# A change to a kernel

A Trainium2 kernel in raw Bass. Each change is traced through the code before it is run; then its result is given, and at the end why.

## The inputs

From the reference program:

~~~python
D_MODEL = 1024
BATCH = 1
SEQ = 256
DEPTH = 1
MIX_WIDTH = D_MODEL
GMLP_WIDTH = MIX_WIDTH // 2
RWKV_WIDTH = MIX_WIDTH - GMLP_WIDTH
HEAD_DIM = 64
GMLP_HEADS = GMLP_WIDTH // HEAD_DIM
RWKV_HEADS = RWKV_WIDTH // HEAD_DIM
CHUNK = 128
DECAY_LORA = 32
ICLR_LORA = 32
GATE_LORA = 96
RWKV_PROJ = 3 * RWKV_WIDTH + DECAY_LORA + ICLR_LORA + GATE_LORA
IN_WIDTH = 2 * GMLP_WIDTH + RWKV_PROJ
N_GROUPS = 4
EXPERTS_PER_GROUP = 8
N_EXPERTS = N_GROUPS * EXPERTS_PER_GROUP
TOP_K = 2
EXPERT_HIDDEN = 512
MOE_BLOCK = 128
RMS_EPS = 1e-6
LN_EPS = 1e-5
GN_EPS = 64e-5
DEPTH_2 = 2
N_HEADS = 16
HEAD_DIM_2 = D_MODEL // N_HEADS
D_FF = ((8 * D_MODEL // 3 + 127) // 128) * 128
CONV_WIDTH = 3
Q_BLOCK = 128
N_MIXERS = 2
N_MOD = 6
N_SB_LAYERS = (DEPTH_2 + 1) // 2
N_FOX_LAYERS = DEPTH_2 // 2
_drawn_inputs = setup_inputs
def setup_inputs(seed=0):
    out = dict(first_inputs(seed))
    for name, value in second_inputs(seed + 1).items():
        if name != "x":
            out[name + "_2"] = value
    return out
def setup_inputs(seed=0):
    import zlib
    import numpy as np
    out = dict(_drawn_inputs(seed))
    spreads = {}
    factors = {'ada_b': 3.933,
     'norm1_g': 2.835,
     'gmlp_ln_w': 6.356,
     'gmlp_ln_b': 8.0,
     'gmlp_bs': 2.789,
     'rwkv_w2': 5.931,
     'rwkv_k_k': 39.128,
     'rwkv_k_a': 4.669,
     'rwkv_gn_w': 6.802,
     'rwkv_gn_b': 47.864,
     'norm2_g': 3.02,
     'router_group_b': 8.0,
     'router_expert_b': 8.0,
     'g_mix_post_2': 2.745,
     'g_ffn_post_2': 2.895,
     'b_conv_2': 7.998}
    for name, (base, spread) in spreads.items():
        noise = np.random.default_rng([zlib.crc32(name.encode()), seed]).standard_normal(out[name].shape)
        drawn = base * np.exp(spread * noise) if base else spread * noise
        out[name] = __import__('jax').numpy.asarray(drawn.astype(out[name].dtype))
    for name, factor in factors.items():
        out[name] = (out[name] * factor).astype(out[name].dtype)
    return out
~~~

## The kernel

This version passes the check below. Parts that the changes do not touch are left out, as marked.

~~~python
from contextlib import ExitStack
import numpy as np
import concourse.bass as bass
from concourse import mybir
F32 = mybir.dt.float32
I32 = mybir.dt.int32
U32 = mybir.dt.uint32
ALU = mybir.AluOpType
ACT = mybir.ActivationFunctionType
AX = mybir.AxisListType
P = 128
D = 1024
TOK = 256
NT = TOK // P
DC = D // P
HALF = 512
NM = HALF // P
HD = 64
NHR = HALF // HD
CH = 64
NE, HID = 32, 512
NG, EPG = 4, 8
WIN = 64
SLOTS = 2 * TOK
NHA = 16
# ... lines 26 to 59 left out
    def to(self, ins, name):
        self.told[name] = self.told.get(name, 0) + 1
        ins.then_inc(self.named(name), 1)
        self.eng.wait_ge(self.named(name), self.told[name])
# ... lines 64 to 75 left out
def build_program(nc, a):
    with ExitStack() as ctx:
        S = Sems(nc, ctx)
# ... lines 79 to 81 left out
        bank = [psum[:, i, :] for i in range(8)]
# ... lines 83 to 85 left out
        def at(off, *shape):
            n = int(np.prod(shape))
            assert off + n <= AR
            v = arena[:, off:off + n]
            if len(shape) == 1:
                return v
            names = "abcd"[:len(shape)]
            return v.rearrange(f"p ({' '.join(names)}) -> p {' '.join(names)}",
                               **{k: s for k, s in zip(names, shape)})
        x = sb("x", [P, NT, D])
        cols = sb("cols", [P, NCOL])
        ident = sb("ident", [P, P])
        ones = sb("ones", [P, P])
        bones = sb("bones", [P, P])
# ... lines 100 to 121 left out
        mtab = level[0:1, 0, 0:3 * NE + 1].bitcast(I32)
# ... lines 123 to 126 left out
        xn = at(2048, NT, D)
# ... lines 128 to 148 left out
        Mst = at(18944, NM, P)
        DCm = at(19456, NM, P)
        gT, bonus, yaT = at(19968, NM, TOK), at(20992, NM, TOK), at(22016, NM, TOK)
        ybT = at(3072, NM, TOK)
        yv, yd, ysq = at(4096, NM, TOK), at(5120, NM, TOK), at(6144, NM, TOK)
# ... lines 154 to 163 stand in the diff
        ym = at(18432, 512)
        actm = at(22016, 4 * WIN)
        gate2b = at(16896, D)
        gate1b = at(19968, D)
        fgb = at(20992, D)
# ... lines 169 to 175 stand in the diff
        xr, x1T = h2, h2T
        rw_scaled = at(4608, DC, 36)
        lts = at(4096, NT, P)
        spread = at(5120, DC, 2, DC)
        modp = small[:, 0:16].rearrange("p (c s) -> p c s", s=2)
# ... lines 181 to 187 stand in the diff
        oT = at(8192, DC, TOK)
        yt = at(10240, NT, D)
        gmixb, gffnb = at(12288, D), at(13312, D)
        diagd = at(14336, DC, P)
        t1 = at(15360, 2, 2, 384)
# ... lines 193 to 209 left out
        rowsel = ident[:, :].rearrange("p (g r) -> p r g", r=32)[:, 0, :]
# ... lines 211 to 216 left out
        def _(sp):
# ... lines 218 to 230 left out
            load(w_cols(a["w_in"], D + 3 * HALF, 160), 1280)
            load(w_cols(a["w_in"], D + HALF), 4096)
            sp.dma_start(lora[0:64, :], a["lora"]).then_inc(S("lora_in"), 16)
            sp.dma_start(g2s[0:96, :], a["g2"]).then_inc(S("lora_in"), 16)
            load(w_cols(a["w_in"], D), 4096)
            sp.dma_start(lnw, a["ln_w"].partition_broadcast(P)).then_inc(S("ln_in"), 16)
            sp.dma_start(lnb, a["ln_b"].partition_broadcast(P)).then_inc(S("ln_in"), 16)
            load(w_cols(a["w_in"], D + 2 * HALF), 4096)
# ... lines 239 to 243 left out
            for half in range(2):
                sp.dma_start(bsb[64 * half:64 * half + 64, :, :],
                             a["bs"][half].partition_broadcast(64)).then_inc(S("ln_in"), 16)
# ... lines 247 to 259 left out
            def load_matrix(i, e, k):
                at_e = bass.ds(i * 2 + e, 1) if e >= FIRST else slice(e, e + 1)
# ... lines 262 to 286 left out
            for layer in range(2):
# ... lines 288 to 312 left out
                def ffn_group(g, w, n, i):
                    wide = bass.ds(g * 512, w)
# ... lines 315 to 332 left out
        def _(pool):
# ... lines 334 to 339 left out
            nc.gpsimd.memset(ones[:, :], 1.0).then_inc(S("consts"), 1)
            g(nc.gpsimd.memset(ident[:, :], 0.0))
            nc.gpsimd.affine_select(out=ident[:, :], in_=ident[:, :], compare_op=ALU.not_equal, fill=1.0, base=0,
                                    pattern=[[-1, P]], channel_multiplier=1).then_inc(S("consts"), 1)
            def rsqrt_of(n, ts=slice(0, 2)):
# ... lines 345 to 348 left out
            g(nc.gpsimd.affine_select(out=bones[:, 0:64], in_=ones[:, 0:64], compare_op=ALU.is_ge, fill=0.0, base=63,
                                      pattern=[[0, 64]], channel_multiplier=-1))
            nc.gpsimd.affine_select(out=bones[:, 64:128], in_=ones[:, 64:128], compare_op=ALU.is_ge, fill=0.0,
                                    base=-64, pattern=[[0, 64]], channel_multiplier=1).then_inc(S("upper_made"), 1)
            for t_, cmp in ((upper[:, :], ALU.is_gt), (upper_inc[:, :], ALU.is_ge)):
                nc.gpsimd.affine_select(out=t_, in_=ones[:, :], compare_op=cmp, fill=0.0, base=0,
                                        pattern=[[1, P]], channel_multiplier=-1).then_inc(S("upper_made"), 1)
            pool.wait_ge(S("upper_made"), 3)
            nc.gpsimd.tensor_tensor(mask_ar[:, 0, :], bones[:, :], upper[:, :], ALU.mult).then_inc(S("masks_made"), 1)
            nc.gpsimd.tensor_tensor(mask_ar[:, 1, :], bones[:, :], upper_inc[:, :], ALU.mult).then_inc(S("masks_made"), 1)
# ... lines 359 to 362 left out
            for l in range(6):
# ... lines 364 to 367 left out
                g(nc.gpsimd.affine_select(out=v, in_=v, compare_op=ALU.is_ge, fill=0.0, base=-b,
                                          pattern=[[-2 * b, n], [0, b]], channel_multiplier=1))
                g(nc.gpsimd.affine_select(out=v, in_=v, compare_op=ALU.is_ge, fill=0.0, base=2 * b - 1,
                                          pattern=[[2 * b, n], [0, b]], channel_multiplier=-1))
            pool.nop().then_inc(S("levels_made"), 1)
            pool.wait_ge(S("x_in"), 32)
            nc.gpsimd.affine_select(out=wsT, in_=wsT, compare_op=ALU.is_ge, fill=0.0, base=0,
                                    pattern=[[0, NHR], [1, P]], channel_multiplier=-1).then_inc(S("ws_masked"), 1)
            rsqrt_of(2)
            g(nc.gpsimd.memset(own, 1.0))
            g(nc.gpsimd.affine_select(out=own, in_=own, compare_op=ALU.is_ge, fill=0.0, base=0,
                                      pattern=[[-16, DC]], channel_multiplier=1))
            nc.gpsimd.affine_select(out=own, in_=own, compare_op=ALU.is_ge, fill=0.0, base=15,
                                    pattern=[[16, DC]], channel_multiplier=-1).then_inc(S("levels_made"), 1)
            pool.wait_ge(S("xt_ready"), 24)
            for c in range(DC):
                g(nc.gpsimd.tensor_copy(takes[:, c, :].rearrange("p (a b) -> p a b", a=DC),
                                        ident[:, :].rearrange("p (b e) -> p e b", e=DC)[:, c:c + 1, :].broadcast_to([P, DC, 16])))
            pool.nop().then_inc(S("levels_made"), 1)
# ... lines 387 to 394 stand in the diff
            g(nc.gpsimd.memset(fg_bias, 0.0))
            g(nc.gpsimd.memset(neg_lower, -1.0))
            g(nc.gpsimd.memset(keep1, 1.0))
            nc.gpsimd.memset(neg_ones, -1.0)
            nc.gpsimd.memset(neg_ge, NEG)
            g(nc.gpsimd.memset(neg_gt, NEG))
            nc.gpsimd.affine_select(out=neg_lower, in_=neg_lower, compare_op=ALU.is_ge, fill=0.0, base=0,
                                    pattern=[[-1, P]], channel_multiplier=1).then_inc(S("neg_made"), 1)
            nc.gpsimd.affine_select(out=neg_ge, in_=neg_ge, compare_op=ALU.is_ge, fill=0.0, base=0,
                                    pattern=[[-1, P]], channel_multiplier=1).then_inc(S("neg_made"), 1)
            nc.gpsimd.affine_select(out=neg_gt, in_=neg_gt, compare_op=ALU.is_gt, fill=0.0, base=0,
                                    pattern=[[1, P]], channel_multiplier=-1).then_inc(S("neg_made"), 1)
        @block.tensor
        def _(pe):
# ... lines 409 to 446 left out
            for u in range(4):
                for cc in range(2):
                    for t in range(NT):
                        last = nc.tensor.transpose(bank[1 + u][:, (2 * cc + t) * P:(2 * cc + t + 1) * P],
                                                   xn[:, t, (2 * u + cc) * P:(2 * u + cc + 1) * P], ident[:, :])
# ... lines 452 to 471 left out
            def features(w, half):
                b = unit_bank()
                for mi in range(2):
                    m = 2 * half + mi
# ... lines 476 to 480 left out
            def low_rank(k, b):
                rs = (slice(0, 32), slice(32, 64), slice(0, 96))[k]
# ... lines 483 to 492 left out
            def head_sums(src, half, b, name):
                mm(b[:, 0:512], bones[:, :], src[:, 2 * half:2 * half + 2, :], start=True, stop=True).then_inc(S(name), 1)
# ... lines 495 to 690 left out
            for half in range(2):
                mm(bank[1 + half][:, :], bones[:, :], yv[:, 2 * half:2 * half + 2, :], start=True, stop=True)\
                    .then_inc(S("gn_mean"), 1)
            pe.wait_ge(S("router_in"), 32)
            for c in range(DC):
                last = mm(bank[7][:, 64:100], modc[:, 0, 24 + c:25 + c].broadcast_to([P, P]), rw[:, c, :],
# ... lines 697 to 699 left out
            for half in range(2):
                mm(bank[3 + half][:, :], bones[:, :], ysq[:, 2 * half:2 * half + 2, :], start=True, stop=True)\
                    .then_inc(S("gn_var"), 1)
            def rows(src, n, b0, freed=None):
# ... lines 704 to 706 left out
                for k in range(2):
                    mm(bank[b0 + k][:, :], ones[:, :], src[:, 4 * k:4 * k + 4, :], start=True, stop=True)\
                        .then_inc(S("rows_done"), 1)
            ws = []
            for n in range(2):
                ws.append(take()[:, 0:4096].rearrange("p (c n) -> p c n", c=DC))
                if n == 0:
                    before = fresh[0]
            for n in range(2):
                for t in range(NT):
                    for c in range(4):
                        last = mm(bank[[1, 5][t] + n][:, :], yaT[:, c, t * P:(t + 1) * P], ws[n][:, c, :],
                                  start=(c == 0), stop=False)
                        if before and c == 0 and n == 0 and t == 0:
# ... lines 721 to 733 left out
            for k in range(4):
# ... lines 735 to 737 left out
                for c in range(4):
                    last = nc.tensor.transpose(bank[(3, 4, 1, 2)[k]][:, c * P:(c + 1) * P],
                                               x[:, t, (4 * n + c) * P:(4 * n + c + 1) * P], ident[:, :])
# ... lines 741 to 755 left out
            for t in range(NT):
                last = nc.tensor.transpose(bank[6][:, 64 * t:64 * t + 36], lts[0:36, t, :], ident[0:36, 0:36])
# ... lines 758 to 761 left out
            mm(bank[6][:, 0:NE], upper[:, :], oh[:, 0], start=True, stop=True).then_inc(S("slot_freed"), 1)
            mm(bank[6][:, NE:2 * NE], ones[:, :], oh[:, 0], start=True, stop=False)
            mm(bank[6][:, NE:2 * NE], upper[:, :], oh[:, 1], start=False, stop=True)
            mm(bank[6][:, 2 * NE:3 * NE], ones[:, :], oh[:, 0], start=True, stop=False)
            mm(bank[6][:, 2 * NE:3 * NE], ones[:, :], oh[:, 1], start=False, stop=True).then_inc(S("pos_done"), 1)
# ... lines 767 to 772 left out
            for c in range(4):
                if c == 2:
                    pe.wait_ge(S("rows_copied"), 4)
                pe.wait_ge(S("perm_ready"), 1)
                gather(c, 0)
# ... lines 778 to 790 stand in the diff
                gather(c, 1).then_inc(S("xs_done"), 1)
            moe_n0 = st_pe.n
# ... lines 793 to 807 stand in the diff
                        o = slice(64 * half, 64 * half + 64)
                        ins = mm(bank[b][o, 0:n], lhsT, w[:, half * n:(half + 1) * n], start=first, stop=last,
                                 tile_position=(0, 64 * half))
                    return ins
                for k, (name, free_sem) in enumerate((("gate_done", "silu_done"), ("up_done", "act_done"))):
                    w = slots(k, DC)
                    if k == 0:
                        pe.wait_ge(S("xw_ready"), done)
                    pe.wait_ge(S(free_sem), done)
                    for c in range(DC):
                        last = product(1 + k, xw[:, c, :], w(c), 256, c == 0, c == DC - 1)
# ... lines 819 to 835 stand in the diff
                        last.then_inc(S(frees[2]), 1)
                last.then_inc(S("down_done"), 1)
            def expert(i, e):
                def entry(n):
                    return mtab[0:1, bass.ds(i * 2 + n, 1)] if e >= FIRST else mtab[0:1, n:n + 1]
                extra = pe.value_load(entry(NE + e), min_val=0, max_val=3)
                before = pe.value_load(entry(2 * NE + e), min_val=1, max_val=4 * NE)
                def slots(k, chunks):
# ... lines 844 to 852 left out
                with pe.If(extra > 0):
                    with pe.Fori(0, extra, 1) as w:
                        window(slots, before + w, None)
                window(slots, before + extra,
                       ["wide_freed" if 3 * e + k <= 3 * MR and (3 * e + k) % MR in (0, 7) else "slot_freed"
                        for k in range(3)])
            gathered()
            for e in range(FIRST):
                expert(0, e)
            with pe.Fori(0, (NE - FIRST) // 2, 1) as i:
                for e in range(FIRST, FIRST + 2):
# ... lines 864 to 888 stand in the diff
                n = turns[0]
                for t in range(NT):
                    pe.wait_ge(S("xn_ready"), 2 * (n - 1) + t)
                    for u in range(4):
                        if t == 1 and u == 2:
# ... lines 894 to 896 left out
                        for cc in range(2):
                            last = nc.tensor.transpose(bank[1 + u][:, (2 * cc + t) * P:(2 * cc + t + 1) * P],
                                                       yt[:, t, (2 * u + cc) * P:(2 * u + cc + 1) * P], ident[:, :])
# ... lines 900 to 907 left out
            for layer in range(2):
                h_n = turn_again()
                L8 = 4 * layer
                for q in range(4):
                    w = take()[:, 0:4096].rearrange("p (c n) -> p c n", c=DC)
                    for half in range(2):
                        u = 2 * q + half
                        if u >= 6:
                            pe.wait_ge(S("q_copied"), L8 + u - 5)
                        for mi in range(2):
                            m = 2 * half + mi
# ... lines 919 to 951 left out
                def scores(m):
# ... lines 953 to 955 left out
                    rows_of = [slice(64 * hh, 64 * hh + 64) for hh in range(2)]
                    if layer == 0:
                        for z, hs in zip(zs, rows_of):
                            mm(z[:, 0:256], KT[hs, m, 0:P], QT[hs, m, :], start=True, stop=False, skip_group_check=True)
                            last = mm(z[:, 256:384], KT[hs, m, P:TOK], QT[hs, m, P:TOK], start=False, stop=False,
                                      skip_group_check=True)
                    else:
                        for z, hs in zip(zs, rows_of):
                            mm(z[:, 0:128], QT[hs, m, 0:P], KT[hs, m, 0:P], start=True, stop=False, skip_group_check=True)
                        for z, hs in zip(zs, rows_of):
                            mm(z[:, 128:384], QT[hs, m, P:TOK], KT[hs, m, :], start=False, stop=False,
                               skip_group_check=True)
                        for hh, z in enumerate(zs):
                            hs, h = slice(64 * hh, 64 * hh + NHA), 64 * hh + 2 * m + hh
                            last = mm(z[:, 0:384], ident[hs, h:h + 1].broadcast_to([NHA, P]), cum3[hs, :], start=False,
                                      stop=True, skip_group_check=True)
                    last.then_inc(S("z_done"), 1)
                def suffix_sums(m):
                    pe.wait_ge(S("sp_ready"), m + 1)
                    for hh in range(2):
# ... lines 976 to 978 left out
                        last = mm(z[:, 128:256], neg_ones, s_[:, 256:384], start=False, stop=True,
                                  skip_group_check=True)
# ... lines 981 to 988 left out
                def output(m):
# ... lines 990 to 996 left out
                    for hh in range(2):
                        h = 2 * m + hh
                        o = bank[7][64 * hh:64 * hh + 64, TOK * (m % 2):TOK * (m % 2) + TOK]
                        mm(o, Vd[:, 0, h * HD:(h + 1) * HD], pt[:, hh, 0:256], start=True, stop=False,
                           skip_group_check=True)
                        last = mm(o[:, P:TOK], Vd[:, 1, h * HD:(h + 1) * HD], pt[:, hh, 256:384], start=False, stop=True,
                                  skip_group_check=True)
# ... lines 1004 to 1034 left out
                w, before = [], None
                for n in range(2):
                    w.append(take()[:, 0:4096].rearrange("p (c n) -> p c n", c=DC))
                    if n == 0:
                        before = fresh[0]
# ... lines 1040 to 1132 left out
                pe.nop().then_inc(S("slot_freed"), 1)
        @block.vector
        def _(dve):
# ... lines 1136 to 1178 left out
            def shifted(u):
                b = bank[1 + u % 4]
                dve.wait_ge(S("shift_ready"), 2 * u + 2)
                for mi in range(2):
                    if u:
                        i, m = (u - 1) // 2, 2 * ((u - 1) % 2) + mi
                        dst, mu = (kT, rT, vT)[i][:, m, :], col("mu_rkv", (4, 0, 8)[i] + m)
                        rows_ = P
                    else:
                        dst, rows_ = (xwa, xg)[mi], (64, 96)[mi]
# ... lines 1189 to 1235 left out
            for half in range(2):
                dve.wait_ge(S("bonus_sums"), half + 1)
# ... lines 1238 to 1284 left out
            def state_of(c):
                for m in range(NM):
                    d(V.tensor_scalar(DCm[:, m, :], bones[:, :], dend[:, m, c:c + 1], None, ALU.mult))
                dve.wait_ge(S("ds_done"), c + 1)
                ds = bank[2].rearrange("p (m v) -> p m v", m=NM)
                if c > 0:
                    d(V.tensor_tensor(Mst, Mst, ds, ALU.add))
                    ds = Mst
                d.to(V.tensor_tensor(Mst, ds, DCm, ALU.mult), "state_ready")
# ... lines 1294 to 1296 left out
            def inverse(T, between=()):
                for l in range(6):
# ... lines 1299 to 1305 left out
                    for g in range(2):
                        n = T * 12 + l * 2 + g
                        xs = Xi[:, 4 * g:4 * g + 4, :]
                        if l == 0:
                            dve.wait_ge(S("p_ready"), n + 1)
                            d.to(V.tensor_tensor(xs, Pm[:, g], b4(ident[:, :]), ALU.add), "x_ready")
# ... lines 1312 to 1315 left out
                    for g in range(2):
# ... lines 1317 to 1319 left out
                        d.to(V.tensor_tensor(xt, xt if l else b4(ident[:, :]),
# ... lines 1321 to 1340 left out
            for half in range(2):
                hs = slice(2 * half, 2 * half + 2)
                dve.wait_ge(S("gn_mean"), half + 1)
                d(V.scalar_tensor_tensor(out=yd[:, hs], in0=bank[1 + half].rearrange("p (m t) -> p m t", m=2),
                                         scalar=-1.0 / HD, in1=yv[:, hs], op0=ALU.mult, op1=ALU.add))
                d.to(V.tensor_tensor(ysq[:, hs], yd[:, hs], yd[:, hs], ALU.mult), "ysq_ready")
# ... lines 1347 to 1351 left out
            d.to(V.tensor_tensor(ybT, yd, gT, ALU.mult), "yb_ready")
            n_diag = [0]
            def make_diag(dst, vec):
                d.to(V.tensor_tensor(dst, ident[:, :].unsqueeze(1).broadcast_to([P, DC, P]),
                                vec.unsqueeze(2).broadcast_to([P, DC, P]), ALU.mult), "diag_ready")
# ... lines 1357 to 1360 left out
            d(V.tensor_tensor(spread, bank[7][:, 128:256].rearrange("p (c s a) -> p c s a", s=2, a=DC),
                              own.unsqueeze(1).unsqueeze(1).broadcast_to([P, DC, 2, DC]), ALU.mult))
# ... lines 1363 to 1365 left out
            d.to(V.tensor_tensor(rw_scaled, rw[:, :, :], modc[:, 0, 32:40].unsqueeze(2).broadcast_to([P, DC, 36]), ALU.mult),
                 "routed")
            make_diag(diag[:, 1], modc[:, 0, 40:48])
            def rv(o, *shape):
                v = rt[:, o:o + int(np.prod(shape))]
                names = "abcd"[:len(shape)]
# ... lines 1372 to 1381 stand in the diff
                    ns = slice(512 * n, 512 * n + 512)
                    dve.wait_ge(S("mix_done"), 2 * t + n + 1)
                    d(V.tensor_tensor(xr[:, t, ns], bank[1 + 4 * t + n][:, :], gate1b[:, ns], ALU.mult))
                    if t == 0 and n == 0:
                        d(V.memset(G8, NEG))
# ... lines 1387 to 1396 left out
            dve.wait_ge(S("iota_made"), 1)
# ... lines 1398 to 1401 left out
            d(V.tensor_copy(G8[:, :, 0:NG], L[:, :, 0:NG]))
# ... lines 1403 to 1406 left out
            d(V.tensor_tensor(ohg, iota[:, 0:NG].unsqueeze(1).broadcast_to([P, NT, NG]),
                              gf.unsqueeze(2).broadcast_to([P, NT, NG]), ALU.is_equal))
            d.to(V.tensor_scalar(ng, m8[:, :, 0], -1.0, None, ALU.mult), "g_max")
            d(V.tensor_tensor(picked, L[:, :, NG:36].rearrange("p t (g e) -> p t g e", g=NG),
                              ohg.unsqueeze(3).broadcast_to([P, NT, NG, EPG]), ALU.mult))
# ... lines 1412 to 1416 left out
            d(V.scalar_tensor_tensor(out=e12, in0=gf.unsqueeze(2).broadcast_to([P, NT, 2]), scalar=float(EPG), in1=i12,
                                     op0=ALU.mult, op1=ALU.add))
            d(V.tensor_tensor(oh12, iota[:, 0:NE].unsqueeze(1).unsqueeze(1).broadcast_to([P, NT, 2, NE]),
                              e12.unsqueeze(3).broadcast_to([P, NT, 2, NE]), ALU.is_equal))
# ... lines 1421 to 1425 left out
            d(V.tensor_scalar(p1, dd, 1.0, None, ALU.add))
            d(V.reciprocal(p1, p1))
            d(V.tensor_tensor(w1, gs, p1, ALU.mult))
            cnt, inc_, st = rv(456, NE), rv(488, NE), rv(520, NE)
            dve.wait_ge(S("pos_done"), 1)
            d(V.tensor_copy(cnt, bank[6][:, 2 * NE:3 * NE]))
            d(V.tensor_tensor_scan(out=inc_, data0=ones[:, 0:NE], data1=cnt, initial=0.0, op0=ALU.mult, op1=ALU.add))
            d(V.tensor_tensor(st, inc_, cnt, ALU.subtract))
            d(V.tensor_tensor(base, bank[6][:, 0:2 * NE].rearrange("p (t e) -> p t e", t=NT),
                              st.unsqueeze(1).broadcast_to([P, NT, NE]), ALU.add))
            d(V.tensor_tensor(prod, oh12, base.unsqueeze(2).broadcast_to([P, NT, 2, NE]), ALU.mult))
            d(V.tensor_reduce(pos, prod, AX.X, ALU.add))
            for t in range(NT):
                d(V.tensor_scalar(perm[:, t, :], iota, pos[:, t, 0:1], None, ALU.is_equal))
# ... lines 1440 to 1449 stand in the diff
                d(V.scalar_tensor_tensor(out=ex, in0=cnt, scalar=float(k * WIN), in1=ex, op0=ALU.is_gt, op1=ALU.add))
            d(V.tensor_scalar(inc_, ex, 1.0, None, ALU.add))
            d(V.tensor_tensor_scan(out=pa, data0=ones[:, 0:NE], data1=inc_, initial=0.0, op0=ALU.mult, op1=ALU.add))
            d(V.tensor_scalar(mtab[0:1, 3 * NE:3 * NE + 1], pa[0:1, NE - 1:NE], 1.0, None, ALU.add))
            d(V.tensor_tensor(pa, pa, inc_, ALU.subtract))
            d(V.tensor_scalar(pa, pa, 1.0, None, ALU.add))
            dve.nop().then_inc(S("act_done"), 1)
            d(V.tensor_copy(mtab[0:1, 0:NE], st[0:1, :]))
            d(V.tensor_copy(mtab[0:1, NE:2 * NE], ex[0:1, :]))
# ... lines 1459 to 1466 stand in the diff
                dve.wait_ge(S("up_done"), done + 1)
                dve.wait_ge(S("act_turned"), done)
# ... lines 1469 to 1475 stand in the diff
                extra = dve.value_load(mtab[0:1, bass.ds(i + NE, 1)], min_val=0, max_val=3)
                before = dve.value_load(mtab[0:1, bass.ds(i + 2 * NE, 1)], min_val=1, max_val=4 * NE)
# ... lines 1478 to 1496 stand in the diff
                d.to(V.scalar_tensor_tensor(out=x[:, t, :], in0=x[:, t, :], scalar=stat[:, 2 + t:3 + t], in1=fgb,
                                       op0=ALU.mult, op1=ALU.mult), "x2_ready")
            def weighted(t, n, done, rowsb):
                dve.wait_ge(S("sq_done"), 2 + done + 2 * t + n + 1)
                half_of(yt, t, n, rowsb)
# ... lines 1502 to 1522 left out
            for layer in range(2):
                lm = 1 + layer
                evac_h(hTd, lm, 0, 8 + 8 * layer)
                if layer == 1:
                    dve.wait_ge(S("fg_done"), 1)
                    H_ = slice(0, NH2)
# ... lines 1529 to 1540 left out
                def post_diag(nm, dst):
                    dve.wait_ge(S("rows_done"), 2 * n_diag[0])
                    d(V.tensor_tensor(spare, modc[:, lm, dst:dst + 8], col(nm, 8 * layer, 8), ALU.mult))
# ... lines 1544 to 1548 left out
                def masked(m):
# ... lines 1550 to 1552 left out
                    neg = (neg_gt if layer else neg_ge).unsqueeze(1).broadcast_to([P, 2, P])
# ... lines 1554 to 1575 left out
                def normalize(m):
# ... lines 1577 to 1579 left out
                    d(V.tensor_tensor(pr[:, m % 2, :, 0:128], pr[:, m % 2, :, 0:128],
                                      sm[:, :, 0:1].broadcast_to([P, 2, 128]), ALU.mult))
                    d.to(V.tensor_tensor(pr[:, m % 2, :, 128:384], pr[:, m % 2, :, 128:384],
                                         sm[:, :, 1:2].broadcast_to([P, 2, 256]), ALU.mult), "prob_ready")
# ... lines 1584 to 1621 left out
                def conv(f, r):
# ... lines 1623 to 1626 left out
                    w = lambda k: cols[:, bass.ds(f + (ww + NFT * k), 1)]
                    V.tensor_scalar(c, z[:, 0:TOK], w(2), cols[:, bass.ds(f + cb, 1)], ALU.mult, ALU.add)\
# ... lines 1629 to 1656 left out
                    scaled_second(8)
        @block.scalar
        def _(act):
            A = nc.scalar.activation
            a_ = Chain(act, S, "scalar_step")
            act.wait_ge(S("cols_in"), 16)
# ... lines 1663 to 1669 stand in the diff
                    act.wait_ge(S("turned"), n + c // 2 + 1)
                    o = (c % 2) * TOK
                    a_.to(A(dst[:, c, :], bank[1 + c // 2][:, o:o + TOK], ACT.Identity, bias=modc[:, lm, sh0 + c:sh0 + c + 1],
                      scale=fcol[:, c:c + 1]), "h_ready_s")
            def square(src, dst, t=1):
                flat = lambda v: v if len(v.shape) == 2 else v.rearrange("p a b -> p (a b)")
                a_.to(A(flat(dst), flat(src), ACT.Square, scale=D ** -0.5, accum_out=stat[:, t:t + 1]), "sq_done")
            def scaled(dst, n):
                act.wait_ge(S("rstd_ready"), n)
                a_.to(A(dst[:, 1, :], x[:, 1, :], ACT.Copy, scale=stat[:, 3:4]), "xn_ready_s")
            parts = [0]
            def part_copy():
# ... lines 1682 to 1685 left out
                a_.to(A(macc[:, :], part, ACT.Copy), "part_copied")
# ... lines 1687 to 1692 left out
            def shift(u):
                b = bank[1 + u % 4]
                act.wait_ge(S("unit_ready"), u + 1)
                for mi in range(2):
                    if u:
                        i, m = (u - 1) // 2, 2 * ((u - 1) % 2) + mi
                        dst, k, rows_ = (kT, rT, vT)[i][:, m, :], (4, 0, 8)[i] + m, P
                    else:
                        dst, k, rows_ = (xwa, xg)[mi], 12 + mi, (64, 96)[mi]
                    a_.to(A(dst[0:rows_, :], b[0:rows_, mi * TOK:(mi + 1) * TOK], ACT.Copy,
# ... lines 1703 to 1709 left out
            for nm, dst, b0, n, bias in (("sw_ready", sw, (5, 6), 0, "w0"), ("a_ready", aT, (7, 5), 2, "a0")):
                for m in range(NM):
                    act.wait_ge(S("lora_done"), n + m // 2 + 1)
                    A(dst[:, m, :], bank[b0[m // 2]][:, (m % 2) * TOK:(m % 2 + 1) * TOK], ACT.Sigmoid,
                      bias=col(bias, m)).then_inc(S(nm), 1)
            shift(3)
            for k in range(2):
                act.wait_ge(S("lora_done"), 5 + k)
                a_.to(A(gT[:, 2 * k:2 * k + 2, :], bank[6 + k].rearrange("p (m t) -> p m t", m=2), ACT.Copy), "g_ready")
# ... lines 1719 to 1738 left out
            for q, dst in ((0, tokv), (2, tokk)):
                for t in range(NT):
                    act.wait_ge(S("tok_turned"), 2 * q + t + 1)
                    a_.to(A(dst[:, t, :], bank[1 + 2 * q + t][:, :], ACT.Copy), "tok_copied")
# ... lines 1743 to 1749 left out
            def row_copies(dst, n, b0):
                for k in range(2):
                    act.wait_ge(S("rows_done"), 2 * (n - 1) + k + 1)
                    a_.to(A(dst[:, 512 * k:512 * (k + 1)], bank[b0 + k][:, :], ACT.Copy), "rows_copied")
# ... lines 1754 to 1759 left out
            a_.to(A(xr[:, 0, :], x[:, 0, :], ACT.Copy, scale=stat[:, 2:3]), "h2_ready")
            act.wait_ge(S("x1_ready"), 2)
            a_(A(xr[:, 1, 0:512], x[:, 1, 0:512], ACT.Square, scale=D ** -0.5, accum_out=half_sq[:, 0:1]))
            a_(A(half_eps[:, 0:1], half_sq[:, 0:1], ACT.Identity, bias=rmseps))
            for n in range(2):
                act.wait_ge(S("turned"), 4 + n + 1)
                a_.to(A(x1T[:, 4 * n:4 * n + 4, 0:P], bank[3 + n].rearrange("p (c t) -> p c t", c=4), ACT.Copy), "h2T_ready")
            act.wait_ge(S("x1_ready"), 3)
            a_(A(xr[:, 1, 512:1024], x[:, 1, 512:1024], ACT.Square, scale=D ** -0.5, accum_out=half_sq[:, 1:2]))
            a_(A(half_sq[:, 1:2], half_sq[:, 1:2], ACT.Ln, bias=half_eps[:, 0:1]))
            a_.to(A(stat[:, 3:4], half_sq[:, 1:2], ACT.Exp, scale=-0.5), "rstd_ready")
            a_.to(A(xr[:, 1, :], x[:, 1, :], ACT.Copy, scale=stat[:, 3:4]), "h2_ready")
            act.wait_ge(S("logits_done"), 2)
            a_.to(A(lts[0:36, 0, :], bank[7][0:36, 256:384], ACT.Copy), "h2T_ready")
            act.wait_ge(S("g_max"), 1)
            for t in range(NT):
                a_.to(A(rt[:, 812 + 4 * t:816 + 4 * t], rt[:, 36 * t:36 * t + NG], ACT.Exp, bias=rt[:, 122 + t:123 + t],
# ... lines 1777 to 1780 left out
            row_copies(gate2b, 2, 3)
            def xs_copy(c):
                act.wait_ge(S("xs_done"), c + 1)
                a_.to(A(xsT[:, c, 0:SLOTS], bank[1 + c % 4][:, :], ACT.Identity, bias=modp[:, c, 0:1],
                        scale=modp[:, c, 1:2]), "xs_copied")
# ... lines 1786 to 1826 stand in the diff
                a_(A(stat[:, t:t + 1], stat[:, t:t + 1], ACT.Ln, bias=rmseps))
                a_.to(A(stat[:, 2 + t:3 + t], stat[:, t:t + 1], ACT.Exp, scale=-0.5), "rstd_ready")
            def y_half(t, n, done):
                act.wait_ge(S("sum_done"), done + 2 * t + n + 1)
                u = 2 * t + n
                a_.to(A(hTd[:, 2 * u:2 * u + 2, :], bank[1 + u].rearrange("p (c t) -> p c t", c=2), ACT.Square,
                        scale=D ** -0.5, accum_out=half_sq[:, u:u + 1]), "sq_done")
# ... lines 1834 to 1838 left out
            def scaled_rest():
                a_.to(A(yt[:, 1, 512:1024], x[:, 1, 512:1024], ACT.Copy, scale=stat[:, 3:4]), "xn_ready_s")
            for t in range(NT):
                row_norm(t, ysum, "x2_sum", t + 1)
                row_norm(t, yt, "x2_ready", t + 1)
            scaled_rest()
            for layer in range(2):
# ... lines 1846 to 1848 left out
                for u in range(4):
                    act.wait_ge(S("qk_done"), 8 * layer + 1 + u)
                    a_.to(A(QT[:, 2 * u:2 * u + 2, :], bank[1 + u].rearrange("p (m t) -> p m t", m=2), ACT.Copy,
                      scale=HD ** -0.5), "q_copied")
                    if layer == 1 and u == 1:
                        H_ = slice(0, NH2)
# ... lines 1855 to 1857 left out
                for u in range(4):
                    act.wait_ge(S("v_done"), 4 * layer + 1 + u)
                    a_.to(A(Vd[:, u % 2, 512 * (u // 2):512 * (u // 2 + 1)], bank[1 + (8 + u) % 6][:, :], ACT.Copy), "v_copied")
# ... lines 1861 to 1873 left out
                def exps(m):
# ... lines 1875 to 1877 left out
                    for hh in range(2):
                        z = bank[1 + 2 * (m % 3) + hh]
                        for t in range(NT):
                            zs = slice(128, 384) if t else slice(0, 128)
# ... lines 1882 to 1886 left out
                def copy_probs(m):
# ... lines 1888 to 1890 left out
                    a_.to(A(t1[:, m % 2], psum[:, 1 + 2 * (m % 3):3 + 2 * (m % 3), 0:384], ACT.Copy), "pt_copied")
# ... lines 1892 to 1994 left out
~~~

## The check

Each version is built for the chip and then run in the instruction-level simulator with its race detector on. The run must end, and the outputs must be finite and agree with the reference within bounds. A version can fail by a data race, a semaphore race, a deadlock, NaN or inf, wrong values, a read of memory that it has not written, or a refusal by the build. The simulator fills memory that was never written with NaN and refuses most reads of bytes that still belong to an earlier tile.

## Change 1, to the kernel above

~~~diff
--- before.py
+++ after.py
@@ -154,10 +154,13 @@
         h2 = at(0, NT, D)
         h2T = at(2048, DC, TOK)
         perm = at(4096, NT, SLOTS)
-        pw = at(5120, NT, SLOTS)
-        pwT = at(6144, 4, TOK)
         xsT = at(7168, DC, SLOTS + WIN)
-        ysT = at(11776, DC, SLOTS + WIN)
+        spread4 = at(14336, NT, 4, P)
+        routes = at(12288, 4, TOK)
+        target = at(13312, NE, 4)
+        window_rows = at(13440, 4)
+        pwin2 = at(13568, 2, TOK)
+        pwin = at(14080, TOK)
         actT = at(16384, 2, P)
         sg = at(16640, 4 * WIN)
         xw = at(17920, DC, WIN)
@@ -169,7 +172,6 @@
         rt = at(22016, 1024)
         iota = at(11776, SLOTS)
         diag = at(7680, 2, DC, P)
-        pw_second = at(16384, SLOTS)
         rw = sb("rw", [P, DC, 36])
         rb = sb("rb", [P, 36])
         cst = sb("cst", [P, 36])
@@ -181,7 +183,6 @@
         own = small[:, 80:88]
         takes = at(11264, DC, P)
         wide = ((at(18944, SLOTF // 2), at(4096, SLOTF // 2)), (at(0, SLOTF // 2), at(2048, SLOTF // 2)))
-        ys = at(0, 4, D)
         ysum = at(4096, NT, D)
         hTd = at(0, DC, TOK)
         QT, KT, Vd = at(2048, DC, TOK), at(4096, DC, TOK), at(6144, NT, D)
@@ -387,8 +388,12 @@
             pool.wait_ge(S("yb_ready"), 1)
             nc.gpsimd.iota(iota, pattern=[[1, SLOTS]], base=0, channel_multiplier=0,
                            allow_small_or_imprecise_dtypes=True).then_inc(S("iota_made"), 1)
+            nc.gpsimd.iota(window_rows, pattern=[[WIN, 4]], base=0, channel_multiplier=1,
+                           allow_small_or_imprecise_dtypes=True).then_inc(S("iota_made"), 1)
             pool.wait_ge(S("rows_done"), 4)
             g(nc.gpsimd.memset(xsT[:, :, SLOTS:SLOTS + WIN], 0.0))
+            g(nc.gpsimd.memset(ym, 0.0))
+            g(nc.gpsimd.memset(pwin, 0.0))
             pool.nop().then_inc(S("iota_made"), 1)
             pool.wait_ge(S("x2_ready"), 2)
             g(nc.gpsimd.memset(wfg, 0.0))
@@ -778,13 +783,10 @@
             pe.wait_ge(S("perm_ready"), 2)
             for c in range(4):
                 gather(c, 1).then_inc(S("xs_done"), 1)
-            pe.wait_ge(S("pw_ready"), 2)
-            for s in range(4):
-                for t in range(NT):
-                    last = nc.tensor.transpose(bank[5 + 2 * (s // 2)][:, ((s % 2) * 2 + t) * P:((s % 2) * 2 + t + 1) * P],
-                                               pw[:, t, s * P:(s + 1) * P], ident[:, :])
-                if s % 2:
-                    last.then_inc(S("pwt_done"), 1)
+            pe.wait_ge(S("routes_ready"), 1)
+            for t in range(NT):
+                mm(bank[5 + 2 * t][:, :], ones[:, :], spread4[:, t].rearrange("p k t -> p (k t)"), start=True,
+                   stop=True).then_inc(S("routes_done"), 1)
             for c in range(4, DC):
                 pe.wait_ge(S("xs_copied"), c - 3)
                 gather(c, 0)
@@ -793,15 +795,21 @@
             pe.wait_ge(S("mtab_ready"), 1)
             def gathered():
                 pe.wait_ge(S("xs_copied"), 8)
-                pe.wait_ge(S("pwt_copied"), 2)
+                pe.wait_ge(S("routes_copied"), 2)
                 for name in ("up_done", "down_done", "act_turned"):
                     pe.nop().then_inc(S(name), 1)
-            def turn_y(done):
-                pe.wait_ge(S("ym_ready"), done)
-                pe.wait_ge(S("ys_copied"), done)
-                for j in range(4):
-                    last = nc.tensor.transpose(bank[5][:, j * P:(j + 1) * P], ym[:, j * P:(j + 1) * P], ident[:, :])
-                last.then_inc(S("y_turned"), 1)
+                pe.wait_ge(S("ym_ready"), 1)
+                pe.wait_ge(S("pwin_made"), 1)
+                for t in range(NT):
+                    add_y(t, first=True)
+            def add_y(t, first=False, name=None):
+                for n in range(2):
+                    hs = slice(64 * n, 64 * n + 64)
+                    last = mm(bank[4 + 2 * t + n][:, :], pwin[hs, t * P:(t + 1) * P], ym[hs, :], start=first,
+                              stop=(name is not None), skip_group_check=True)
+                    if name:
+                        last.then_inc(S(name), 1)
+                return last
             def window(slots, done, frees):
                 def product(b, lhsT, w, n, first, last):
                     for half in range(2):
@@ -819,17 +827,18 @@
                         if frees and c == 0:
                             last.then_inc(S(frees[k]), 1)
                     last.then_inc(S(name), 1)
-                    if k == 0:
-                        turn_y(done)
+                pe.wait_ge(S("ym_ready"), done)
+                pe.wait_ge(S("pwin_made"), done)
+                add_y(0)
                 pe.wait_ge(S("act_done"), done + 1)
                 pe.wait_ge(S("actT_ready"), done)
                 for j in range(2):
-                    last = nc.tensor.transpose(bank[4][:, j * P:(j + 1) * P],
+                    last = nc.tensor.transpose(bank[1][:, TOK + j * P:TOK + (j + 1) * P],
                                                actm.rearrange("p (q j) -> p j q", j=2)[:, j, :], ident[:, :])
                 last.then_inc(S("act_turned"), 1)
+                add_y(1).then_inc(S("y_added"), 1)
                 w = slots(2, 4)
                 pe.wait_ge(S("actT_ready"), done + 1)
-                pe.wait_ge(S("ym_ready"), done)
                 for k in range(4):
                     last = product(3, actT[:, k % 2, 64 * (k // 2):64 * (k // 2) + 64], w(k), 512, k == 0, k == 3)
                     if frees and k == 0:
@@ -864,25 +873,10 @@
                     expert(i, e)
             st_pe.n += 15 * RING
             total = pe.value_load(mtab[0:1, 3 * NE:3 * NE + 1], min_val=1, max_val=4 * NE)
-            turn_y(total)
-            pe.wait_ge(S("ys_copied"), total + 1)
-            for s in range(4):
-                for k in range(2):
-                    u = 2 * s + k
-                    if u >= 6:
-                        pe.wait_ge(S(f"yst_copied{k}"), s - 2)
-                    for c in range(4):
-                        last = nc.tensor.transpose(bank[1 + u % 6][:, c * P:(c + 1) * P],
-                                                   ysT[:, 4 * k + c, s * P:(s + 1) * P], ident[:, :])
-                    last.then_inc(S("ys_turned"), 1)
-            pe.wait_ge(S("yst_copied0"), 4)
-            pe.wait_ge(S("yst_copied1"), 4)
+            pe.wait_ge(S("ym_ready"), total)
+            pe.wait_ge(S("pwin_made"), total)
             for t in range(NT):
-                for n in range(2):
-                    for s in range(4):
-                        last = mm(bank[1 + 2 * t + n][:, :], pwT[:, s, t * P:(t + 1) * P], ys[:, s, n * 512:(n + 1) * 512],
-                                  start=(s == 0), stop=(s == 3))
-                    last.then_inc(S("moe_done"), 1)
+                add_y(t, name="moe_done")
             turns = [1]
             def turn_again(x3=None):
                 turns[0] += 1
@@ -1372,10 +1366,12 @@
                 return v.rearrange(f"p ({' '.join(names)}) -> p {' '.join(names)}", **dict(zip(names, shape)))
             L, G8, m8, i8 = rv(0, NT, 36), rv(72, NT, 8), rv(88, NT, 8), rv(104, NT, 8).bitcast(U32)
             gf, ng, gs, dd = rv(120, NT), rv(122, NT), rv(124, NT), rv(126, NT)
-            p1, w1, w2, ohg = rv(128, NT), rv(130, NT), rv(132, NT), rv(134, NT, NG)
+            vals = rv(824, NT, 4)
+            p1, w1, w2, ohg = rv(128, NT), vals[:, :, 2], vals[:, :, 3], rv(134, NT, NG)
             picked, sel, s8, si = rv(144, NT, NG, EPG), rv(208, NT, EPG), rv(224, NT, 8), rv(240, NT, 8).bitcast(U32)
             i12, e12, oh12, oh = rv(256, NT, 2), rv(260, NT, 2), rv(264, NT, 2, NE), rv(392, NT, NE)
-            base, prod, pos = rv(552, NT, NE), rv(616, NT, 2, NE), rv(744, NT, 2)
+            base, prod, pos = rv(552, NT, NE), rv(616, NT, 2, NE), vals[:, :, 0:2]
+            beyond = rv(840, NE, 4)
             dve.wait_ge(S("rows_copied"), 2)
             for t in range(NT):
                 for n in range(2):
@@ -1440,10 +1436,16 @@
                 d.to(V.scalar_tensor_tensor(out=perm[:, t, :], in0=iota, scalar=pos[:, t, 1:2], in1=perm[:, t, :],
                                             op0=ALU.is_equal, op1=ALU.add), "perm_ready")
             d(V.tensor_tensor(w2, w1, dd, ALU.mult))
-            for t in range(NT):
-                d(V.tensor_scalar(pw[:, t, :], iota, pos[:, t, 0:1], w1[:, t:t + 1], ALU.is_equal, ALU.mult))
-                d(V.tensor_scalar(pw_second, iota, pos[:, t, 1:2], w2[:, t:t + 1], ALU.is_equal, ALU.mult))
-                d.to(V.tensor_tensor(pw[:, t, :], pw[:, t, :], pw_second, ALU.add), "pw_ready")
+            d.to(V.tensor_tensor(spread4.rearrange("p t k q -> p (t k) q"), ident[:, :].unsqueeze(1).broadcast_to([P, 8, P]),
+                                 vals.rearrange("p t k -> p (t k)").unsqueeze(2).broadcast_to([P, 8, P]), ALU.mult),
+                 "routes_ready")
+            dve.wait_ge(S("iota_made"), 2)
+            d(V.scalar_tensor_tensor(out=window_rows, in0=bones[:, 127:128].broadcast_to([P, 4]), scalar=-float(WIN),
+                                     in1=window_rows, op0=ALU.mult, op1=ALU.add))
+            d(V.tensor_tensor(target, st.unsqueeze(2).broadcast_to([P, NE, 4]),
+                              window_rows.unsqueeze(1).broadcast_to([P, NE, 4]), ALU.add))
+            d(V.tensor_tensor(beyond, target, inc_.unsqueeze(2).broadcast_to([P, NE, 4]), ALU.is_ge))
+            d(V.scalar_tensor_tensor(out=target, in0=beyond, scalar=float(8 * SLOTS), in1=target, op0=ALU.mult, op1=ALU.add))
             ex, pa = rv(748, NE), rv(780, NE)
             d(V.tensor_scalar(ex, cnt, float(WIN), None, ALU.is_gt))
             for k in (2, 3):
@@ -1459,8 +1461,10 @@
             d.to(V.tensor_copy(mtab[0:1, 2 * NE:3 * NE], pa[0:1, :]), "mtab_ready")
             mod_columns()
             dve.nop().then_inc(S("actT_ready"), 1)
-            dve.wait_ge(S("iota_made"), 2)
-            def act_pass(start, done):
+            dve.wait_ge(S("iota_made"), 3)
+            dve.nop().then_inc(S("pwin_made"), 1)
+            dve.wait_ge(S("routes_copied"), 2)
+            def act_pass(start, row, done):
                 dve.wait_ge(S("up_done"), done)
                 V.tensor_copy(xw, xsT[:, :, bass.ds(start, WIN)]).then_inc(S("xw_ready"), 1)
                 dve.wait_ge(S("silu_done"), done + 1)
@@ -1469,7 +1473,12 @@
                 V.tensor_tensor(actm, bank[2][:, 0:4 * WIN], sg, ALU.mult).then_inc(S("act_done"), 1)
                 dve.wait_ge(S("act_turned"), done + 1)
                 dve.wait_ge(S("down_done"), done)
-                V.tensor_copy(actT.rearrange("p a b -> p (a b)"), bank[4][:, 0:4 * WIN]).then_inc(S("actT_ready"), 1)
+                V.tensor_copy(actT.rearrange("p a b -> p (a b)"), bank[1][:, TOK:2 * TOK]).then_inc(S("actT_ready"), 1)
+                V.scalar_tensor_tensor(out=pwin2, in0=routes[:, 0:2, :], scalar=target.rearrange("p e w -> p (e w)")[:, bass.ds(row, 1)],
+                                       in1=routes[:, 2:4, :], op0=ALU.is_equal, op1=ALU.mult).then_inc(S("pwin_parts"), 1)
+                dve.wait_ge(S("pwin_parts"), done)
+                dve.wait_ge(S("y_added"), done)
+                V.tensor_tensor(pwin, pwin2[:, 0, :], pwin2[:, 1, :], ALU.add).then_inc(S("pwin_made"), 1)
             within = "the passes of an expert begin within its slots"
             with dve.Fori(0, NE, 1) as i:
                 start = dve.value_load(mtab[0:1, bass.ds(i, 1)], min_val=0, max_val=SLOTS)
@@ -1478,19 +1487,18 @@
                 with dve.If(extra > 0):
                     with dve.Fori(0, extra, 1) as w:
                         act_pass(nc.s_assert_within(start + w * WIN, 0, SLOTS, skip_runtime_bounds_check_because=within),
+                                 nc.s_assert_within(i * 4 + w, 0, 4 * NE - 1, skip_runtime_bounds_check_because=within),
                                  before + w)
                 act_pass(nc.s_assert_within(start + extra * WIN, 0, SLOTS, skip_runtime_bounds_check_because=within),
+                         nc.s_assert_within(i * 4 + extra, 0, 4 * NE - 1, skip_runtime_bounds_check_because=within),
                          before + extra)
-            for s in range(4):
-                dve.wait_ge(S("ys_turned"), 2 * s + 1)
-                d.to(V.tensor_copy(ys[:, s, 0:512], bank[1 + (2 * s) % 6][:, :]), "yst_copied0")
-            def half_of(dst, t, n, rowsb):
+            def half_of(dst, t, n, rowsb, b0=1):
                 hs = slice(512 * n, 512 * n + 512)
-                d(V.tensor_tensor(dst[:, t, hs], bank[1 + 2 * t + n][:, :], rowsb[:, hs], ALU.mult))
+                d(V.tensor_tensor(dst[:, t, hs], bank[b0 + 2 * t + n][:, :], rowsb[:, hs], ALU.mult))
             def combined(t):
                 for n in range(2):
                     dve.wait_ge(S("moe_done"), 2 * t + n + 1)
-                    half_of(ysum, t, n, gate2b)
+                    half_of(ysum, t, n, gate2b, 4)
                 d.to(V.tensor_tensor(x[:, t, :], x[:, t, :], ysum[:, t, :], ALU.add), "x2_sum")
             def final_norm(t):
                 dve.wait_ge(S("rstd_ready"), 4 + 2 * t + 1)
@@ -1663,7 +1671,6 @@
             a_.to(A(silc, col("c2", 0, 8), ACT.Silu), "silu_c")
             act.nop().then_inc(S("silu_f"), 2)
             act.nop().then_inc(S("silu_done"), 1)
-            act.nop().then_inc(S("ys_copied"), 2)
             def evac_h(dst, lm, sh0, n, fc):
                 act.wait_ge(S("fcol_ready"), fc)
                 for c in (2, 3, 6, 7):
@@ -1786,41 +1793,31 @@
             act.wait_ge(S("routed"), 2)
             for c in range(4):
                 xs_copy(c)
-            for k in range(2):
-                act.wait_ge(S("pwt_done"), k + 1)
-                a_.to(A(pwT[:, 2 * k:2 * k + 2, :], bank[5 + 2 * k].rearrange("p (m t) -> p m t", m=2), ACT.Copy), "pwt_copied")
+            for t in range(NT):
+                act.wait_ge(S("routes_done"), t + 1)
+                a_.to(A(routes[:, :, t * P:(t + 1) * P], bank[5 + 2 * t].rearrange("p (k t) -> p k t", k=4), ACT.Copy),
+                      "routes_copied")
             for c in range(4, DC):
                 xs_copy(c)
             nc.scalar.preload_act_table_set("silu_and_others")
             act.wait_ge(S("mtab_ready"), 1)
-            act.wait_ge(S("iota_made"), 2)
+            act.wait_ge(S("iota_made"), 3)
             act.nop().then_inc(S("ym_ready"), 1)
-            def pass_(start, done):
+            def pass_(done):
                 act.wait_ge(S("gate_done"), done)
                 act.wait_ge(S("act_done"), done)
                 A(sg, bank[1][:, 0:4 * WIN], ACT.Silu).then_inc(S("silu_done"), 1)
                 act.wait_ge(S("down_done"), done + 1)
-                act.wait_ge(S("y_turned"), done)
+                act.wait_ge(S("y_added"), done)
                 A(ym, bank[3][:, :], ACT.Copy).then_inc(S("ym_ready"), 1)
-                act.wait_ge(S("y_turned"), done + 1)
-                act.wait_ge(S("ys_copied"), done + 1)
-                A(ysT[:, :, bass.ds(start, WIN)].rearrange("p (h j) w -> p j h w", h=2),
-                  bank[5].rearrange("p (j h w) -> p j h w", j=4, h=2), ACT.Copy).then_inc(S("ys_copied"), 1)
-            within = "the passes of an expert begin within its slots"
             with act.Fori(0, NE, 1) as i:
-                start = act.value_load(mtab[0:1, bass.ds(i, 1)], min_val=0, max_val=SLOTS)
                 extra = act.value_load(mtab[0:1, bass.ds(i + NE, 1)], min_val=0, max_val=3)
                 before = act.value_load(mtab[0:1, bass.ds(i + 2 * NE, 1)], min_val=1, max_val=4 * NE)
                 with act.If(extra > 0):
                     with act.Fori(0, extra, 1) as w:
-                        pass_(nc.s_assert_within(start + w * WIN, 0, SLOTS, skip_runtime_bounds_check_because=within),
-                              before + w)
-                pass_(nc.s_assert_within(start + extra * WIN, 0, SLOTS, skip_runtime_bounds_check_because=within),
-                      before + extra)
+                        pass_(before + w)
+                pass_(before + extra)
             nc.scalar.preload_act_table_set("natural_log_exp_and_others")
-            for s in range(4):
-                act.wait_ge(S("ys_turned"), 2 * s + 2)
-                a_.to(A(ys[:, s, 512:1024], bank[1 + (2 * s + 1) % 6][:, :], ACT.Copy), "yst_copied1")
             def row_norm(t, dst, sem, n):
                 act.wait_ge(S(sem), n)
                 a_(A(dst[:, t, :], x[:, t, :], ACT.Square, scale=D ** -0.5, accum_out=stat[:, t:t + 1]))
~~~

### Trace

1. Hunks in order.
 - Layout: `pw`, `pwT`, `ysT`, `pw_second`, `ys` go. `spread4` 14336–15360, `routes` 12288–13312, `target` 13312–13440, `window_rows` 13440–13444, `pwin2` 13568–14080 and `pwin` 14080–14336 come.
 - Pool: a second iota, memsets of `ym` and `pwin`; `iota_made` now reaches 3.
 - PE: `ones` products into banks 5 and 7 replace the `pw` transposes; `add_y` accumulates in banks 4–7; the activation transposes move to bank 1, columns 256–511; the closing un-permutation goes.
 - DVE: `vals`, `beyond`, `target`; `pwin2` and `pwin` per pass; `combined` reads banks 4–7.
 - ACT: `routes` copies; no `ysT` writes; `y_added` replaces `y_turned`.

2. Space. `xsT` ends at 7168+8·576 = 11776, `iota` covers 11776–12288, and the new views fill 12288–13444 and 13568–15360 without overlap. `actT` starts at 16384; `ym` is 18432–18944, under `wide` at 18944. All of 12288–15360 was formerly inside `ysT`, but `ysT` was first written in the passes, whereas `window_rows` is written after `yb_ready` and `pwin` after `rows_done` 4. The earlier tenants are in lines left out (128–148), so this point rests on nothing printed against it. Later tenants `gmixb` (12288) and `diagd` (14336) belong to the following layers, after `moe_done`.

3. `rt` offsets. `vals` is 824–832 and `beyond` 840–968, inside 1024. ACT's exponentials write 812–820 and `pa` ends at 812. `actm` covers rt 0–256, so it misses them. `p1` keeps its own words. The strided `w1`, `w2` and `pos` outputs are ordinary free-dimension steps.

4. Is `iota_made` ambiguous? Values are iota 1, window_rows 2, nop 3. The Trainium skill says each Q7 core starts an instruction only after its share of the previous one, so the first iota completes no later than the second. DVE needs iota at 1, `window_rows` at 2, the zeros at 3. The nop follows memsets issued through the `g` chain, as does the existing `xsT` memset before the same nop.

5. The routes. `spread4[p,t,k,q] = ident[p,q]·vals[p,t,k]`; a product with `ones` puts `vals[q,t,k]` in every partition at column 128k+q. The copy with `k=4` stores it in `routes[:,k,t·P+q]`: k 0,1 are positions, 2,3 weights. Each output is 512 fp32, one bank. PE waits `routes_ready`, ACT `routes_done` t+1, DVE `routes_copied` 2. Positions are below 512 and each column sums one nonzero value, so fp32 keeps equality exact; the body of `mm` is left out.

6. The targets. `bones[:,127]` is 1 for p ≥ 64, so `window_rows` becomes 64w + p mod 64 in both halves. `target` adds `st[e]`. `beyond` compares with `inc_` while it is still the inclusive count; `d(V.tensor_scalar(inc_, ex, 1.0, ...))` comes later. A row past the expert's end gets +4096 and matches no position, which also covers an empty expert and the ragged last window. Row index i·4+w peaks at 31·4+3 = 127, inside 128.

7. Does the geometry of `add_y` match? `product(3, ...)` leaves output columns 512·half on partitions 64·half+slot of bank 3, so `ym[64n:64n+64]` is model half n. `pwin[hs, tokens]` is K=64, M=128, against 512 columns. Banks 4+2t+n receive tokens t, half n; `combined` uses `b0=4` in the same order. Row tile 0 writes only banks 4 and 6, row tile 64 only 5 and 7, so the two-row-tile collision in one bank does not arise among these products. The operand form at partition 64 without `tile_position` is also that of `scores`.

8. Accumulation. `gathered` runs `add_y(t, first=True)` with zero operands: `start=True` overwrites all of each bank over 128 partitions. The Trainium skill says `first_mm` clears the bank's bits; nothing else in the expert loop starts a group in 4–7, since gate, up and down use 1, 2, 3. Before this, bank 4's gathers are covered by `xs_copied` 8, banks 5 and 7 by `routes_copied` 2, and bank 6's counts were read before `perm_ready`. `mod_columns()` is left out, but `pwin_made` 1 is issued after it on DVE.

9. First trip, done=1. Starting values: silu_done, act_done, up_done, down_done, act_turned, actT_ready, ym_ready, pwin_made all 1; y_added and pwin_parts 0. DVE writes `xw` (xw_ready 1). PE does gate and up, then `add_y(0)` on zeros since ym_ready and pwin_made are 1. ACT raises silu_done to 2; DVE makes `actm`, act_done 2. PE transposes, act_turned 2, then `add_y(1)` sets y_added 1 without an intervening wait. DVE copies `actT` (down_done 1 suffices), writes `pwin2`, waits pwin_parts 1 and y_added 1, writes `pwin`, pwin_made 2. PE's down needs actT_ready 2, giving down_done 2; ACT needs that and y_added 1, then ym_ready 2. No cycle.

10. Middle trip, done=k. PE needs ym_ready k and pwin_made k, raised in pass k−1. Overwriting `ym` or `pwin` needs y_added k, the completion of the last of the four products; the Trainium skill states that matmuls complete in program order. Is `pwin2` overwritten while the previous sum reads it? Pass k waits act_turned k+1, PE gets there only after pwin_made k, so that sum has finished.

11. Bank 1 is now shared by gate and transposes. Transposes wait act_done k+1, and DVE passed silu_done k+1 first, so ACT's read is finished. They also wait actT_ready k, so the previous copy is finished. The next gate product follows PE's `actT_ready` done+1 wait, so it cannot meet the DVE copy. The gate group is closed when the transposes clear bits.

12. Removed waits. `turn_y` protected bank 5 and `ym`; the `ym` job passes to y_added, and bank 5 is now only accumulated into during the passes. The dropped `ym_ready` wait before down is met by the earlier one in the same window, protecting bank 3.

13. Last trip. `total` is the pass count plus 1; the final pass raises ym_ready and pwin_made to that. The final `add_y` applies it, incrementing moe_done four times in bank order. Afterwards `yt` transposes reuse bank 4 only after `xn_ready`, which descends from x2_sum and so from DVE's read of banks 4 and 5. Banks 6 and 7 are read before token tile 1 is normalised, which later full-width products need; some of those waiting lines are left out.

14. Legality. `scalar_tensor_tensor` uses SBUF operands from partition 0 with a [P,1] dynamic scalar, as `conv` does. Pool touches no PSUM. Semaphore names fall in number.

15. Weighing. Counts, banks and values all close. The riskiest new access is DVE's rewrite of `pwin` while PE may still read it, closed by `dve.wait_ge(S("y_added"), done)`. What remains is the earlier use of 12288–15360 and 18432–18944 by hidden tenants. A pass is forecast.

Verdict before the run: it passes the check (chance of passing: 77 in 100).

### Result

The version passed the check. It also gave the right result on a Trainium2 chip.

## Why change 1 passed

A near version failed with a data race:

~~~text
RaceCondition: Serialization hazard (Pool instruction with Q7 core 4 writing SBUF partitions 64-79 then Pool instruction with Q7 core 0 writing SBUF partitions 64-79): the earlier instruction is Pool instruction #55 and engine Pool is only synchronized with Pool instructions through #54 when the current instruction issues; two Q7 cores both reading, or both writing, the same 16 SBUF partitions at the same time can corrupt data and hang the Pool engine (seen on trn2 hardware). Make the Pool engine wait for the earlier instruction's completion before it issues the current one.
Earlier instruction:
[cut]
~~~

From that version to this one:

~~~diff
--- before.py
+++ after.py
@@ -389,7 +389,6 @@
             nc.gpsimd.iota(iota, pattern=[[1, SLOTS]], base=0, channel_multiplier=0,
                            allow_small_or_imprecise_dtypes=True).then_inc(S("iota_made"), 1)
-            for half in range(2):
-                nc.gpsimd.iota(window_rows[64 * half:64 * half + 64, :], pattern=[[WIN, 4]], base=0, channel_multiplier=1,
-                               allow_small_or_imprecise_dtypes=True).then_inc(S("iota_made"), 1)
+            nc.gpsimd.iota(window_rows, pattern=[[WIN, 4]], base=0, channel_multiplier=1,
+                           allow_small_or_imprecise_dtypes=True).then_inc(S("iota_made"), 1)
             pool.wait_ge(S("rows_done"), 4)
             g(nc.gpsimd.memset(xsT[:, :, SLOTS:SLOTS + WIN], 0.0))
@@ -1441,5 +1440,7 @@
                                  vals.rearrange("p t k -> p (t k)").unsqueeze(2).broadcast_to([P, 8, P]), ALU.mult),
                  "routes_ready")
-            dve.wait_ge(S("iota_made"), 3)
+            dve.wait_ge(S("iota_made"), 2)
+            d(V.scalar_tensor_tensor(out=window_rows, in0=bones[:, 127:128].broadcast_to([P, 4]), scalar=-float(WIN),
+                                     in1=window_rows, op0=ALU.mult, op1=ALU.add))
             d(V.tensor_tensor(target, st.unsqueeze(2).broadcast_to([P, NE, 4]),
                               window_rows.unsqueeze(1).broadcast_to([P, NE, 4]), ALU.add))
@@ -1461,5 +1462,5 @@
             mod_columns()
             dve.nop().then_inc(S("actT_ready"), 1)
-            dve.wait_ge(S("iota_made"), 4)
+            dve.wait_ge(S("iota_made"), 3)
             dve.nop().then_inc(S("pwin_made"), 1)
             dve.wait_ge(S("routes_copied"), 2)
@@ -1801,5 +1802,5 @@
             nc.scalar.preload_act_table_set("silu_and_others")
             act.wait_ge(S("mtab_ready"), 1)
-            act.wait_ge(S("iota_made"), 4)
+            act.wait_ge(S("iota_made"), 3)
             act.nop().then_inc(S("ym_ready"), 1)
             def pass_(done):
~~~

The easiest place to break was Pool's fill of `window_rows` right after `iota`, with no wait between them. Both write all 128 partitions from partition 0, so, with the cores counted from the operand's start partition as in the message below, each Q7 core writes the same 16 partitions in both. The Trainium skill says a core starts the next instruction once its own share of the last is done, so no two cores meet.

The near version filled it by halves, through `window_rows[64 * half:64 * half + 64, :]`. Its second half starts at partition 64, so core 0 writes 64-79, which core 4 writes in any instruction covering 128 partitions from 0. The message names that pair of cores. The pair is likely `iota` (#55) and the `half` = 1 fill: the `half` = 0 fill covers only 0-63, so its core 4 writes nothing there. Pool was synchronized only through #54. The rule about two cores on the same partitions comes from the message.

This version moves the partition restart to Vector: `scalar=-float(WIN)` times `bones[:, 127:128]`, which is 1 from partition 64 up, added to `window_rows` gives 64w + p mod 64 in both halves. It runs after `dve.wait_ge(S("iota_made"), 2)`, which covers both fills.

The trace in hindsight. The forecast was right. Step 4 came nearest: it ordered the completions of the two fills by each Q7 core's own share, which is true. That order alone does not keep two cores off the same 16 partitions; here they stay apart because both fills start at partition 0, a condition step 4 did not state, and it never tested a restart at partition 64; step 15 ranked `pwin` as the riskiest access instead. Step 6 did recover the value, 64w + p mod 64. Step 2's earlier and later tenants, step 5's body of `mm`, step 8's `mod_columns()` and part of step 13's waits rested on left-out lines. The simulator pass settles those doubts for the checker, and the chip run gave the right result.

To carry over. When consecutive Pool instructions with no wait between them write overlapping partitions, compare their start partitions: a different start gives the same 16 partitions to a different Q7 core, which needs a wait on the earlier instruction's completion.
